# A change to a kernel

A Trainium2 kernel in Tile for eight cores. Each change is traced through the code before it is run; then its result is given, and at the end why.

## The inputs

From the reference program:

~~~python
D_MODEL = 1024
BATCH = 1
SEQ = 512
DEPTH = 1
ROPE_THETA = 500000.0
NORM_EPS = 1e-6
MLA_HEADS = 8
MLA_NOPE = 64
MLA_ROPE = 32
MLA_V = 64
KV_LORA = 4 * MLA_V
Q_LORA = 3 * KV_LORA
ATTN_Q_BLOCK = 128
MOBA_HEADS = 8
MOBA_HD = 64
MOBA_ROT = MOBA_HD // 4
MOBA_BLOCK = 256
MOBA_TOPK = 3
MOBA_Q_CHUNK = 32
N_GROUPS = 4
EXPERTS_PER_GROUP = 8
N_EXPERTS = N_GROUPS * EXPERTS_PER_GROUP
EXPERT_TOPK = 2
EXPERT_FF = 256
EXPERT_BLOCK = 256
IN_SPLITS = (Q_LORA, KV_LORA, MLA_ROPE,
             MOBA_HEADS * MOBA_HD, MOBA_HEADS * MOBA_HD, MOBA_HEADS * MOBA_HD,
             D_MODEL, D_MODEL)
IN_WIDTH = sum(IN_SPLITS)
kernel_name = 'hybrid_mla_moba_hmoe_block'
_drawn_inputs = setup_float32
def setup_float32(seed: int = 0) -> dict:
    key = jax.random.key(0)
    ks = jax.random.split(key, 20)
    f32 = jnp.float32
    L = DEPTH
    def dense(k, shape, fan_in):
        return jax.random.normal(k, shape, f32) * fan_in ** -0.5
    def gain(k, shape):
        return 1.0 + 0.02 * jax.random.normal(k, shape, f32)
    return {
        'x': jax.random.normal(ks[0], (BATCH, SEQ, D_MODEL), f32),
        'attn_norm': gain(ks[1], (L, D_MODEL)),
        'w_in': dense(ks[2], (L, D_MODEL, IN_WIDTH), D_MODEL),
        'q_norm': gain(ks[3], (L, Q_LORA)),
        'w_uq': dense(ks[4], (L, Q_LORA, MLA_HEADS * (MLA_NOPE + MLA_ROPE)), Q_LORA),
        'kv_norm': gain(ks[5], (L, KV_LORA)),
        'w_ukv': dense(ks[6], (L, KV_LORA, MLA_HEADS * (MLA_NOPE + MLA_V)), KV_LORA),
        'w_o_mla': dense(ks[7], (L, MLA_HEADS * MLA_V, D_MODEL), MLA_HEADS * MLA_V),
        'w_o_moba': dense(ks[8], (L, MOBA_HEADS * MOBA_HD, D_MODEL), MOBA_HEADS * MOBA_HD),
        'w_out': dense(ks[9], (L, D_MODEL, D_MODEL), D_MODEL),
        'ffn_norm': gain(ks[10], (L, D_MODEL)),
        'w_router_group': dense(ks[11], (L, D_MODEL, N_GROUPS), D_MODEL),
        'b_router_group': 0.01 * jax.random.normal(ks[12], (L, N_GROUPS), f32),
        'w_router_expert': dense(ks[13], (L, N_GROUPS, D_MODEL, EXPERTS_PER_GROUP), D_MODEL),
        'b_router_expert': 0.01 * jax.random.normal(ks[14], (L, N_GROUPS, EXPERTS_PER_GROUP), f32),
        'w_exp_gate': dense(ks[15], (L, N_EXPERTS, D_MODEL, EXPERT_FF), D_MODEL),
        'w_exp_up': dense(ks[16], (L, N_EXPERTS, D_MODEL, EXPERT_FF), D_MODEL),
        'w_exp_down': dense(ks[17], (L, N_EXPERTS, EXPERT_FF, D_MODEL), EXPERT_FF),
        'final_norm': gain(ks[18], (D_MODEL,)),
    }
def setup_float32(seed=0):
    import zlib
    import numpy as np
    out = dict(_drawn_inputs(seed))
    spreads = {}
    factors = {'attn_norm': 4.088,
     'q_norm': 5.575,
     'kv_norm': 8.0,
     'b_router_group': 27.408,
     'b_router_expert': 29.28,
     'final_norm': 8.433,
     'ffn_norm': 8.0}
    for name, (base, spread) in spreads.items():
        noise = np.random.default_rng([zlib.crc32(name.encode()), seed]).standard_normal(out[name].shape)
        drawn = base * np.exp(spread * noise) if base else spread * noise
        out[name] = jnp.asarray(drawn.astype(out[name].dtype))
    for name, factor in factors.items():
        out[name] = (out[name] * factor).astype(out[name].dtype)
    return out
def setup_inputs():
    return {k: jnp.asarray(v).astype(jnp.bfloat16) for k, v in setup_float32(0).items()}
~~~

## The kernel

This version passes the check below. Parts that the changes do not touch are left out, as marked.

~~~python
# ... lines 1 to 6 stand in the diff
ALU = mybir.AluOpType
ACT = mybir.ActivationFunctionType
AX = mybir.AxisListType
GROUP = [list(range(8))]
CAP = 64
BIG = 1e4
EPS = 1e-6
def input_shard_spec():
    ex = (None, ("core_a", "core_b", "hbm"), None, None)
    return {"w_exp_gate": ex, "w_exp_up": ex, "w_exp_down": ex}
def _rope(rot):
    half = rot // 2
    inv = np.power(np.float32(500000.0), -np.arange(half, dtype=np.float32) / np.float32(half)).astype(np.float32)
    ang = np.arange(512, dtype=np.float32)[:, None] * inv[None, :]
    return np.cos(ang).astype(np.float32), np.sin(ang).astype(np.float32)
def _tables():
    c, s = _rope(32)
    ct, st = c.T, s.T
    cc = np.concatenate([ct, ct])
    ss = np.concatenate([-st, st])
    scale = np.float32(96 ** -0.5)
    tabq = np.ones((96, 512), np.float32)
    tabq[64:] = cc
    tabq *= scale
    tab = np.zeros((3, 128, 512), np.float32)
    tab[0, 0:96] = tabq
    tab[1] = np.concatenate([ss] * 4) * scale
    tab[2, 64:96] = cc
    tab[2, 96:128] = ss
    cm, sm = _rope(16)
    tabm = np.stack([cm, sm], 1).reshape(4, 128, 16).transpose(1, 0, 2).reshape(128, 64)
# ... lines 38 to 40 left out
    mod32 = (i[:, None] % 32 == i[None, :] % 32).astype(np.float32)
    cst = np.concatenate([np.broadcast_to(np.arange(CAP, dtype=np.float32) - np.float32(BIG), (128, CAP)), tabm, mod32, np.broadcast_to(np.arange(1, 9, dtype=np.float32) * CAP, (128, 8))], 1)
# ... lines 43 to 48 left out
        ],
        1,
    ).astype(ml_dtypes.bfloat16)
    return tab, np.ascontiguousarray(cst, np.float32), np.ascontiguousarray(cstb)
ORDER = """
c0 rxsq c1 rxv c2 rxs c3 wkr0 c4 c5 c6 wkr1 c7 kr zg0 zg1 swc0@G zh0 wa0@PE1 zl0 zh1 q00 zsq zl1 q01 wa1@PE0 psq swc1@G wa2@PE0 q11 rcc kr1 q10 rcp
sw0 wa3@PE0 prow swc2@G q20 rc sw1 tq kr2 zs2 q21 pq0 zh2 kr3 sw2 zl2 pk0 wm1@V kv0 wm0@G kv1 qs wmh1 pq1 x0 pqa pk1@A x1 wml1@G xc0@V wmh0 x2 pk4
xc1@A m00 pk3@V pk2@V x3 wml0@V e1 m10 xc2@V m01 xc3@V m20 m11 e1x e1w rxm kah wg0@G qah m21 kal@V ev1 qal@V ev0 pv ev2 rope0 vmh0 S3 vah vml0 wg1@V
wgh0 pt0 mx3 wgl0@G m30 wgh1 val S1 ex3 m31 mx1 kmh0 qmh0 rc3 wgl1@G kc00@A T3 kml0 ev3 S2 qml0 ex1 rope1 cp3@A T1 S0 mx2 vmh1 cp1@A pt1 vml1 kc10@V
rc1 ex2 mx0 pv3 S5 kmh1 ob3 qmh1 rc2 T2 kc01@V ex0 mx5 pv1 S4 cp2@A qml1 T0 g00 ob1 ex5 g10 cp0@V rc0 pv2 kml1 pv0 g01 rc5 ob2 kc11@A T5 ob0 g02 mx4
om0 cp5@V ex4 pv5 rc4 S7 oh0 ob5 ol0 S6 mx7 g11 os0 g03 g12 mx6 ex7 g04 g13 g05 ex6 rc7 T7 g14 rc6 cp7@A T4 T6 cp4@V g15 cp6@A pv7 g16 ob7 g06 g17 pv4
pv6 g07 ob4 g18 ob6 g08 g19 om1 g110 oh1 g09 g111 g010 ol1 g112 g011 os1 g113 g012 g114 g013 g115 g014 gs1 g015 gs0 gsend
# ... lines 61 to 74 stand in the diff
    def op(self, name, eng, dur, deps=(), fn=None, uses=(), rel=0.0, lat=0.2, alt=None):
        deps = deps.split() if isinstance(deps, str) else list(deps)
        self.ops[name] = dict(name=name, eng=eng, dur=dur, deps=deps, fn=fn, uses=uses.split() if uses else [], rel=rel, lat=lat, alt=alt or {})
    def run(self, order):
        for w in order.split():
            name, _, e = w.partition("@")
            o = self.ops[name]
            if o["fn"] is not None:
                o["fn"](e or o["eng"]) if o["alt"] else o["fn"]()
def kernel(tc, ins, outs):
    nc = tc.nc
    out = outs[0]
    V, A, G, T, SP = nc.vector, nc.scalar, nc.gpsimd, nc.tensor, nc.sync
# ... lines 88 to 92 left out
    with tc.sbuf_pool(name="sb", bufs=1) as sb, tc.psum_pool(name="ps", bufs=1) as ps:
        def st(shape, dt=F32, name=None, **kw):
            return sb.tile(shape, dt, name=name, **kw)
        def bank(name, dt=F32, tag="a", bufs=2, n=512):
            return ps.tile([128, n], dt, name=name, tag=tag, bufs=3 if tag == "s" else bufs)
        def after(d, first):
            tc.add_manual_dep(
                d.ins,
                first.ins.name,
# ... lines 102 to 104 left out
        def bulk(out_ap, in_ap, depth=3, dep=None):
            d = SP.dma_start(out=out_ap, in_=in_ap)
            if len(chain) >= depth:
                after(d, chain[-depth])
            if dep is not None:
                after(d, dep)
            chain.append(d)
# ... lines 112 to 115 left out
        def exchange(dst, src, **kw):
            with tc.collective(replica_groups=GROUP, shared_outs=[dst], sems=1) as cc:
                (recv,) = cc.sems
                inc = cc.remote_dma_broadcast_einops(kw.pop("dst_view", dst), src, remote_sem=recv, **kw)
                cc.wait_inc(recv, inc, acquire=[dst])
        def powm(dst, src):
            G.tensor_tensor(out=dst, in0=src, in1=mhalf[0 : src.shape[0], 0 : src.shape[1]], op=ALU.pow)
        w_in = ins["w_in"][0].rearrange("(k p) n -> p k n", p=128)
        cstb = st([128, 512], BF16, "cstb")
        identb, maskb, trib = cstb[:, 0:128], cstb[:, 128:256], cstb[:, 256:512]
# ... lines 126 to 128 left out
        A.dma_start(out=cstb[:], in_=cstb_d[:, :])
        A.dma_start(out=gvr[0:8], in_=ins["attn_norm"][0].rearrange("(k p) -> k p", p=128))
        A.dma_start(out=gvr[8:14], in_=ins["q_norm"][0].rearrange("(k p) -> k p", p=128))
        A.dma_start(out=gvr[14:16], in_=ins["kv_norm"][0].rearrange("(k p) -> k p", p=128))
        pid = SP.partition_id()
        bulk(xo[:], ins["x"][0, bass.ds(pid * 64, 64), :], depth=4)
        for q in range(8):
            bulk(wc[:, q], w_in[:, q, 0:1056], depth=4)
# ... lines 137 to 141 left out
        wuq_in = ins["w_uq"][0].rearrange("(b p) n -> p b n", p=128)
        bulk(wuq[:, 0:2], wuq_in[:, 0:2], depth=4)
        bulk(wukv[:], ins["w_ukv"][0].rearrange("(b p) n -> p b n", p=128), depth=4)
        bulk(wuq[:, 2:4], wuq_in[:, 2:4], depth=4)
        bulk(tab[:], tab_d[:, :, bass.ds(pid * 64, 64)].rearrange("a p t -> p a t"), depth=4)
        bulk(wuq[:, 4:6], wuq_in[:, 4:6], depth=4)
        wm = st([128, 8, 192], BF16, "wm", tag="u16")
        for q in range(3):
            bulk(wm[:, :, 64 * q : 64 * q + 64], w_in[:, :, bass.ds(pid * 64 + (1056 + 512 * q), 64)], depth=4)
        xall = st([128, 4, 1024], BF16, "xall", tag="t8a")
        for j in range(4):
            bulk(xall[:, j], ins["x"][0, 128 * j : 128 * j + 128], depth=4)
        cst = st([128, cst_np.shape[1]], F32, "cst")
        iota, mod32, steps = cst[:, 0:64], cst[:, 128:256], cst[:, 256:263]
# ... lines 156 to 158 left out
        def load_gu(e):
            for g, nm in enumerate(("w_exp_gate", "w_exp_up")):
                for h in range(2):
                    bulk(wgu[:, e, g, 4 * h : 4 * h + 4], ins[nm][0, e].rearrange("(k p) f -> p k f", p=128)[:, 4 * h : 4 * h + 4])
        ms = tc.manual_schedule(engines={mybir.EngineType.PE, mybir.EngineType.DVE, mybir.EngineType.Activation, mybir.EngineType.Pool})
        ms.__enter__()
# ... lines 165 to 172 left out
        G.tensor_copy(out=identf, in_=identb)
        identh = st([128, 128], F16, "identh")
        G.tensor_copy(out=identh[:], in_=identb)
# ... lines 176 to 181 left out
        junk = st([128, 1024], BF16, "junk")
# ... lines 183 to 195 left out
        V.tensor_copy(out=gvf[:, 0:16], in_=pgv[:, 0:16])
# ... lines 197 to 206 left out
        cc1 = tc.collective(replica_groups=GROUP, shared_outs=[rv1[:], rx8[:]], sems=2)
        state = {"cc": cc1.__enter__()}
# ... lines 209 to 212 left out
            (A.copy if e == "A" else EN[e].tensor_copy)(out=out, in_=in_)
# ... lines 214 to 251 left out
        def rx_send():
            powm(rxo[:, 0:1], rxo[:, 3:4])
            state["incx"] = state["cc"].remote_dma_broadcast_einops(
                rx8[:].rearrange("p (r f) -> p r f", f=1), rxo[:, 0:1], remote_sem=state["cc"].sems[1], repeat="R p f -> S p R f"
# ... lines 256 to 271 left out
            op(f"zg{i}", "V", (0.2, 0.48)[i], "c7", lambda bs=bs: V.tensor_tensor(out=zg[:, bs], in0=pcv()[:, bs], in1=bc(gvf[:, 8 + bs.start : 8 + bs.stop], 64), op=ALU.mult), "pc:a")
        for i, bs in enumerate(zparts):
            op(f"zh{i}", "A", (0.2, 0.32, 0.2)[i], ("zg0", "zg1", "zs2")[i], lambda bs=bs: A.copy(out=zhl[:, bs, 0], in_=zg[:, bs]))
            op(f"zl{i}", "V", (0.2, 0.34, 0.2)[i], f"zh{i}", lambda bs=bs: V.tensor_tensor(out=zhl[:, bs, 1], in0=zg[:, bs], in1=zhl[:, bs, 0], op=ALU.subtract))
# ... lines 276 to 338 left out
            op(f"pq{g}", "V", 0.34, f"q2{g} tq", lambda g=g: V.tensor_tensor(out=pay[0:96, 4 * g : 4 * g + 4, 0:64], in0=pqv(g)[0:96], in1=bm(tq[0:96, 0], 4), op=ALU.mult), f"pq{g}:s")
# ... lines 340 to 347 left out
        gfn = st([128, 256], BF16, "gfn")
# ... lines 349 to 361 left out
        def e1_send():
            state["inc"] = state["cc"].remote_dma_broadcast_einops(
                rv1[:].rearrange("p a (r f) -> p a r f", r=8),
                pay[:].rearrange("p s (a f) -> p s a f", a=2),
                remote_sem=state["cc"].sems[0],
# ... lines 367 to 370 left out
        def e1_wait():
            cc = state["cc"]
            cc.wait_inc(cc.sems[1], state["incx"], acquire=[rx8[:]])
            cc.wait_inc(cc.sems[0], state["inc"], acquire=[rv1[:]])
# ... lines 375 to 389 left out
            op(f"wm{h}", "G", 1.42, [], lambda e, ks=ks: EN[e].tensor_tensor(out=wmf[:, ks], in0=wm[:, ks], in1=bc(gvf[:, ks], 192), op=ALU.mult), rel=27.1, alt=dict(G=1.42, V=0.87))
            op(f"wmh{h}", "A", 0.73, f"wm{h}", lambda ks=ks: A.copy(out=wmhl[:, ks, 0], in_=wmf[:, ks]))
            op(f"wml{h}", "V", 0.87, f"wmh{h}", lambda e, ks=ks: EN[e].tensor_tensor(out=wmhl[:, ks, 1], in0=wmf[:, ks], in1=wmhl[:, ks, 0], op=ALU.subtract), alt=dict(V=0.87, G=1.55))
# ... lines 393 to 448 left out
            op(f"qml{h}", "V", 0.34, f"qmh{h}", lambda h=h, cs=cs: V.scalar_tensor_tensor(out=qm[64:128, cs], in0=ptv(h, 0), scalar=0.125, in1=qm[0:64, cs], op0=ALU.mult, op1=ALU.subtract), u)
            op(f"kml{h}", "V", 0.34, f"kmh{h}", lambda h=h, cs=cs: V.tensor_tensor(out=km[0:64, 1, cs], in0=ptv(h, 1), in1=km[0:64, 0, cs], op=ALU.subtract), u)
# ... lines 451 to 453 left out
            op(f"vml{h}", "G", 0.38, f"vmh{h}", lambda js=js: G.tensor_tensor(out=vm[:, js, 1], in0=qk[:, js, 2], in1=vm[:, js, 0], op=ALU.subtract))
# ... lines 455 to 464 left out
        def do_s(t):
            hd, i = tiles[t]
            n, d = 128 * (i + 1), 128 * i
            S = psum(f"S{t}", "s")
# ... lines 469 to 472 left out
            for z, (qf, kf) in enumerate(tm):
                T.matmul(S[:, d:n], lhsT=qf(i), rhs=kf(d, n), start=z == 0, stop=False)
            T.matmul(S[:, d:n], lhsT=identb, rhs=maskb, start=False, stop=True)
        def do_x(t):
            n = 128 * (tiles[t][1] + 1)
            P = st([128, 512], F16, "P", bufs=3)
            A.activation(P[:, 0:n], psum(f"S{t}", "s")[:, 0:n], ACT.Exp, bias=nms[:, t, 0:1], accum_out=nms[:, t, 1:2])
# ... lines 480 to 494 left out
        def do_o(t):
            hd, i = tiles[t]
            V.tensor_scalar(out=ob[:, hd, i], in0=psum("po", "c")[:, 64 * t : 64 * t + 64], scalar1=nms[:, t, 1:2], scalar2=None, op0=ALU.mult)
        for t, (hd, i) in enumerate(tiles):
            n = 128 * (i + 1)
            if hd:
                hs = range(1 + (i > 1))
                sd = [f"{nm}{h}" for h in hs for nm in ("qml", "kc0", "kc1")]
                vd = [f"vml{h}" for h in hs]
# ... lines 504 to 506 left out
            op(f"S{t}", "PE", 0.0006 * (nt * n + 128) + 0.05, sd, lambda t=t: do_s(t), f"S{t}:s")
            op(f"mx{t}", "V", 0.07 + 0.00105 * n, f"S{t}", lambda t=t, n=n: V.tensor_reduce(out=nms[:, t, 0:1], in_=psum(f"S{t}", "s")[:, 0:n], axis=AX.X, op=ALU.max, negate=True), f"S{t}:s")
            op(f"ex{t}", "A", 0.24 + 0.00083 * n, f"mx{t}", lambda t=t: do_x(t), f"S{t}:s P{t}:P")
            op(f"rc{t}", "V", 0.07, f"ex{t}", lambda t=t: V.reciprocal(out=nms[:, t, 1:2], in_=nms[:, t, 1:2]))
            op(f"T{t}", "PE", 0.08 * (i + 1), f"ex{t}", lambda t=t: do_t(t), f"P{t}:P pT{t}:b")
            op(f"cp{t}", "V", 0.08 + 0.0005 * n, f"T{t}", lambda e, t=t: do_c(t, e), f"pT{t}:b PT{t}:PT", alt=dict(V=0.08 + 0.0005 * n, A=0.08 + 0.0008 * n))
            op(f"pv{t}", "PE", 0.07 * (i + 1), vd + [f"cp{t}"], lambda t=t: do_v(t), f"PT{t}:PT po:c")
# ... lines 514 to 518 left out
        for g in range(2):
            op(f"wg{g}", "G", 1.85, "e1w", lambda e, g=g: EN[e].tensor_tensor(out=wgf[:, g], in0=wgt[:, g], in1=bc(gvf[:, 0:8], 128), op=ALU.mult), rel=35.0 + 1.5 * g, alt=dict(G=1.85, V=1.14))
            op(f"wgh{g}", "A", 0.95, f"wg{g}", lambda g=g: A.copy(out=wghl[:, g, 0], in_=wgf[:, g]))
            op(f"wgl{g}", "G", 2.07, f"wgh{g}", lambda e, g=g: EN[e].tensor_tensor(out=wghl[:, g, 1], in0=wgf[:, g], in1=wghl[:, g, 0], op=ALU.subtract), alt=dict(G=2.07, V=1.14))
            for z in range(16):
                dz = [f"wg{'hl'[z // 8]}{g}"] + (["xc0", "xc1", "xc2", "xc3"] if z == 0 else [f"g{g}{z - 1}"])
                op(f"g{g}{z}", "PE", 0.27, dz, lambda z=z, g=g: gate_mm(16 * g + z), f"pg{g}:a")
# ... lines 526 to 536 left out
        def cc2():
            if "cc2" not in state:
                state["cc2m"] = tc.collective(replica_groups=GROUP, shared_outs=[rv2[:, 0], rv2[:, 1], rvg[:]], sems=3)
                state["cc2"] = state["cc2m"].__enter__()
            return state["cc2"]
        def o_send(a):
            state[f"i{a}"] = cc2().remote_dma_broadcast_einops(
                rv2[:, a].rearrange("p q s t -> p q (s t)"),
                pay2[:, a].rearrange("p r s t -> p r (s t)"),
                remote_sem=cc2().sems[a],
                rearrange="R (p q) S f -> S (R p) q f",
                sizes={"q": 4},
            )
        def g_send():
            state["ig"] = cc2().remote_dma_broadcast_einops(rvg[:], gsc[:], remote_sem=cc2().sems[2], rearrange="R p S a f -> S p R a f")
        for a in range(2):
            op(f"om{a}", "PE", 0.55, [f"ob{4 * a + i}" for i in range(4)], lambda a=a: o_mm(a), f"poT{a}:b")
            op(f"oh{a}", "A", 0.48, f"om{a}", lambda a=a: o_hi(a), f"poT{a}:b")
            op(f"ol{a}", "V", 0.6, f"oh{a}", lambda a=a: o_lo(a), f"poT{a}:b")
            op(f"os{a}", "G", 0.3, f"ol{a} e1w", lambda a=a: o_send(a))
        op("gsend", "G", 0.3, "gs0 gs1 e1w", g_send)
        pl_.run(ORDER)
        cc, i0, i1, ig, paid = state["cc2"], state["i0"], state["i1"], state["ig"], state["paid"]
        packed, wrn = state["packed1"], state["wrn"]
        woa = st([128, 4, 1024], BF16, "woa", tag="t9")
        wob = st([128, 4, 1024], BF16, "wob", tag="t8a")
        for w, nm in ((woa, "w_o_mla"), (wob, "w_o_moba")):
            for q in range(2):
                bulk(w[:, :, 512 * q : 512 * q + 512], ins[nm][0].rearrange("(p j) n -> p j n", j=4)[:, :, 512 * q : 512 * q + 512])
        wout = st([128, 8, 1024], BF16, "wout", tag="t16")
        for q in range(4):
            bulk(wout[:, 2 * q : 2 * q + 2], ins["w_out"][0].rearrange("(k p) n -> p k n", p=128)[:, 2 * q : 2 * q + 2])
# ... lines 569 to 574 stand in the diff
        wrhl = st([128, 2, 8, 36], BF16, "wrhl")
        def gf_mm():
            T.transpose(psum("zgf", "c", BF16, 1024)[:, 0:8], gvr2[:], identb[0:8, 0:8])
        def rw_mm():
            prw = psum("zrw", "b", BF16, 1024)
            for e in range(8):
                T.transpose(prw[:, 32 * e : 32 * e + 32], wrn[:, bass.ds(e, 128, step=8)], identb[0:32, 0:32])
            for g in range(4):
                T.transpose(prw[:, 256 + 8 * g : 264 + 8 * g], wrgn[:, bass.ds(g, 128, step=4)], identb[0:8, 0:8])
        def rw_v():
            prw = psum("zrw", "b")
            prwv = prw[:, 0:256].rearrange("p (e g k) -> p g k e", e=8, g=4)
            V.tensor_tensor(out=wrf[:, :, 0:4], in0=prw[:, 256:288].rearrange("p (g k) -> p k g", g=4), in1=bc(gvf[:, 16:24], 4), op=ALU.mult)
            for g in range(4):
                V.tensor_tensor(out=wrf[:, :, 4 + 8 * g : 12 + 8 * g], in0=prwv[:, g], in1=bc(gvf[:, 16:24], 8), op=ALU.mult)
        op("gfm", "PE", 0.11, [], gf_mm, "zgf:c")
        op("gfv", "V", 0.08, "gfm", lambda: V.tensor_copy(out=gvf[:, 16:24], in_=psum("zgf", "c")[:, 0:8]), "zgf:c")
        op("rwm", "PE", 0.6, [], rw_mm, "zrw:b*")
        op("rwv", "V", 0.66, "rwm gfv", rw_v, "zrw:b*")
        op("rwh", "A", 0.3, "rwv", lambda: A.copy(out=wrhl[:, 0], in_=wrf[:]))
        op("rwl", "G", 0.6, "rwh", lambda: G.tensor_tensor(out=wrhl[:, 1], in0=wrf[:], in1=wrhl[:, 0], op=ALU.subtract))
# ... lines 596 to 601 left out
        r1 = st([64, 4], F32, "r1")
        cc2m = state["cc2m"]
        op("w0", "G", 0.02, [], lambda: cc.wait_inc(cc.sems[0], i0, acquire=[rv2[:, 0]]), rel=56.0)
        op("w1", "G", 0.02, "w0", lambda: cc.wait_inc(cc.sems[1], i1, acquire=[rv2[:, 1]]), rel=57.0)
        def wg_wait():
            cc.wait_inc(cc.sems[2], ig, acquire=[rvg[:]])
            cc2m.__exit__(None, None, None)
        op("w2", "G", 0.02, "w1", wg_wait, rel=60.1)
# ... lines 610 to 617 left out
        def mx_v(a, h):
            bs = slice(4 * h, 4 * h + 4)
            V.scalar_tensor_tensor(out=mx[:, a, bs], in0=rvg[:, bs, a], scalar=1.0, in1=psum(f"zA{a}{h}", "s")[:, 0:256].rearrange("p (b t) -> p b t", b=4), op0=ALU.add, op1=ALU.mult)
        def px_mm(n, kh):
            for b in range(4 * n, 4 * n + 4):
                for k in range(4 * kh, 4 * kh + 4):
                    for s in range(2):
                        T.matmul(psum(f"zx{n}", "b")[:, 64 * (b % 4) : 64 * (b % 4) + 64], lhsT=wout[:, k, 128 * b : 128 * b + 128], rhs=mhl[:, k, s], start=k == 0 and b % 4 == 0 and s == 0, stop=k == 7 and s == 1, skip_group_check=True)
        def x1_v(n):
            bs = slice(4 * n, 4 * n + 4)
            V.scalar_tensor_tensor(out=x1T[:, bs], in0=psum(f"zx{n}", "b")[:, 0:256].rearrange("p (b t) -> p b t", b=4), scalar=0.5, in1=xT0[:, bs], op0=ALU.mult, op1=ALU.add)
# ... lines 629 to 635 left out
        for h in range(2):
            bs = slice(4 * h, 4 * h + 4)
            op(f"rg{h}", "V", 0.6, "w2", lambda h=h: V.tensor_tensor(out=rg(h), in0=rg(h), in1=bm(rc[:, 2], 8), op=ALU.mult))
            op(f"th{h}", "A", 0.52, f"rg{h}", lambda h=h: A.activation(rg(h), rg(h), ACT.Tanh, scale=0.5))
            for a in range(2):
                op(f"A{a}{h}", "PE", 1.07, f"w{a}", lambda a=a, h=h: pA_mm(a, h), f"zA{a}{h}:s*")
                op(f"mx{a}{h}", "V", 0.34, f"A{a}{h} th{h}", lambda a=a, h=h: mx_v(a, h), f"zA{a}{h}:s*")
            op(f"ma{h}", "V", 0.34, f"mx0{h} mx1{h}", lambda bs=bs: V.tensor_tensor(out=mx[:, 0, bs], in0=mx[:, 0, bs], in1=mx[:, 1, bs], op=ALU.add))
            op(f"mh{h}", "A", 0.31, f"ma{h}", lambda bs=bs: A.copy(out=mhl[:, bs, 0], in_=mx[:, 0, bs]))
            op(f"ml{h}", "V", 0.34, f"mh{h}", lambda bs=bs: V.tensor_tensor(out=mhl[:, bs, 1], in0=mx[:, 0, bs], in1=mhl[:, bs, 0], op=ALU.subtract))
        for n in range(2):
            bs, cs = slice(4 * n, 4 * n + 4), slice(512 * n, 512 * n + 512)
            for kh in range(2):
                op(f"x{n}{kh}", "PE", 1.07, [f"ml{kh}"] + ([f"x{n}0"] if kh else []), lambda n=n, kh=kh: px_mm(n, kh), f"zx{n}:b*")
            op(f"xv{n}", "V", 0.34, f"x{n}1", lambda n=n: x1_v(n), f"zx{n}:b*")
            op(f"xh{n}", "A", 0.31, f"xv{n}", lambda bs=bs: A.copy(out=x1hl[:, 0, bs], in_=x1T[:, bs]))
            op(f"xl{n}", "V", 0.34, f"xh{n}", lambda bs=bs: V.tensor_tensor(out=x1hl[:, 1, bs], in0=x1T[:, bs], in1=x1hl[:, 0, bs], op=ALU.subtract))
            op(f"xt{n}", "PE", 0.53, f"xv{n}", lambda n=n: xt_mm(n), f"zt{n}:s*")
            op(f"sq{n}", "A", 0.57, f"xt{n}", lambda n=n: A.activation(junk[0:64, 0:512], psum(f"zt{n}", "s")[0:64], ACT.Square, scale=1.0 / 32, accum_out=r1[:, n : n + 1]), f"zt{n}:s*")
            op(f"l{n}0", "PE", 0.2, [f"xh{n}", "rwl"] + (["l00"] if n else []), lambda n=n: l_mm(n, 0), "zl:c")
            op(f"l{n}1", "PE", 0.1, [f"xl{n}", "l00"] + (["l01", "l10"] if n else []), lambda n=n: l_mm(n, 1), "zl:c")
            op(f"t{n}", "V", 0.6, f"xt{n}", lambda n=n, cs=cs: V.tensor_tensor(out=tg[:, cs], in0=psum(f"zt{n}", "s")[0:64], in1=gff[:, cs], op=ALU.mult), f"zt{n}:s*")
        def r1_v():
            V.tensor_scalar(out=r1[:, 2:3], in0=r1[:, 0:1], scalar1=r1[:, 1:2], scalar2=EPS, op0=ALU.add, op1=ALU.add)
        op("r1", "V", 0.13, "sq0 sq1", r1_v)
        op("r1p", "G", 0.51, "r1", lambda: powm(r1[:, 3:4], r1[:, 2:3]))
        hf = st([64, 1024], BF16, "hf", tag="u15")
# ... lines 663 to 666 left out
        def cc3():
            if "cc3" not in state:
                state["cc3m"] = tc.collective(replica_groups=GROUP, shared_outs=[hall[:, :, 0:512], hall[:, :, 512:1024], Wl[:], Wall[:]], sems=4)
                state["cc3"] = state["cc3m"].__enter__()
            return state["cc3"]
        def hf_op(n, e):
            cs = slice(512 * n, 512 * n + 512)
            if e == "A":
                d = A.activation(hf[:, cs], tg[:, cs], ACT.Copy, scale=r1[:, 3:4])
            else:
                d = EN[e].tensor_scalar(out=hf[:, cs], in0=tg[:, cs], scalar1=r1[:, 3:4], scalar2=None, op0=ALU.mult)
            state["hfd"] = d
# ... lines 679 to 692 stand in the diff
        pen = st([64, 4], F32, "pen")
        em = st([64, 4, 8], F32, "em")
        emf = em[:].rearrange("p g e -> p (g e)")
        top = st([64, 8], F32, "top")
        ex = st([64, 32], F32, "ex")
        W = st([64, 32], F32, "W")
        gl = L[:, 0:4]
        op("L", "V", 0.17, "l11 r1p", lambda: V.scalar_tensor_tensor(out=L[:], in0=psum("zl", "c")[0:64, 0:36], scalar=r1[:, 3:4], in1=br[:], op0=ALU.mult, op1=ALU.add), "zl:c")
        op("gm", "V", 0.08, "L", lambda: V.tensor_reduce(out=sc[:, 0:1], in_=gl, axis=AX.X, op=ALU.max, negate=True))
        op("ge", "A", 0.3, "gm", lambda: A.activation(ge[:], gl, ACT.Exp, bias=sc[:, 0:1], accum_out=sc[:, 1:2]))
        op("pen", "V", 0.1, "gm", lambda: V.tensor_scalar(out=pen[:], in0=gl, scalar1=sc[:, 0:1], scalar2=0.0, op0=ALU.add, op1=ALU.is_lt))
        op("em", "V", 0.1, "pen", lambda: V.scalar_tensor_tensor(out=em[:], in0=bc(pen[:], 8), scalar=-1e30, in1=L[:, 4:36].rearrange("p (g e) -> p g e", g=4), op0=ALU.mult, op1=ALU.add))
        op("top", "V", 0.1, "em", lambda: V.max(top[:], emf))
        op("ed", "V", 0.1, "top", lambda: V.tensor_scalar(out=ex[:], in0=emf, scalar1=top[:, 0:1], scalar2=None, op0=ALU.subtract))
        op("ex", "A", 0.2, "ed", lambda: A.activation(ex[:], ex[:], ACT.Exp))
# ... lines 708 to 717 stand in the diff
            c3.wait_inc(c3.sems[k], state[("h0", "h1", "wi", "wai")[i]], acquire=[d])
# ... lines 719 to 732 stand in the diff
            op(f"x1l{n}", "V", 0.6, f"x1h{n}", lambda n=n, cs=cs: V.tensor_tensor(out=x1[:, 1, cs], in0=psum(f"zt{n}", "s")[0:64], in1=x1[:, 0, cs], op=ALU.subtract), f"zt{n}:s*")
        msk = st([128, 16], BF16, "msk")
        Wf = Wl[:].rearrange("p j e -> p (j e)")
        rk = st([128, 16], F32, "rk")
        sel = st([128, 4, 4, CAP], BF16, "sel", tag="u8")
        selw = st([128, 4, 4, CAP], BF16, "selw", tag="u9")
        XT = st([128, 8, 4 * CAP], BF16, "XT", tag="t8b")
        yb = st([128, 2, 1024], BF16, "yb", tag="uw1")
# ... lines 741 to 747 stand in the diff
                    T.matmul(psum("zk", "c")[:, 4 * j : 4 * j + 4], lhsT=trib[:, 0:128] if jj == j else trib[:, 128:256], rhs=msk[:, 4 * jj : 4 * jj + 4], start=jj == 0, stop=jj == j)
        op("msk", "V", 0.1, "wb2", lambda: V.tensor_scalar(out=msk[:], in0=Wf, scalar1=0.0, scalar2=None, op0=ALU.is_gt))
        op("zk", "PE", 0.28, "msk", rk_mm, "zk:c")
        op("rk", "V", 0.1, "zk", lambda: V.scalar_tensor_tensor(out=rk[:], in0=msk[:], scalar=-BIG, in1=psum("zk", "c")[:, 0:16], op0=ALU.mult, op1=ALU.add), "zk:c")
        for j in range(4):
            op(f"se{j}", "V", 0.34, "rk", lambda j=j: V.tensor_tensor(out=sel[:, j], in0=bm(iota, 4), in1=bc(rk[:, 4 * j : 4 * j + 4], CAP), op=ALU.is_equal))
            op(f"sw{j}", "V", 0.34, f"se{j}", lambda e, j=j: EN[e].tensor_tensor(out=selw[:, j], in0=sel[:, j], in1=bc(Wl[:, j], CAP), op=ALU.mult), alt=dict(V=0.34, G=0.55))
        def warm2(n):
# ... lines 756 to 762 stand in the diff
        def gu_mm(e, k):
            for m in range(4):
                T.matmul(psum(f"zg{e}", "s")[:, 64 * m : 64 * m + 64], lhsT=wgu[:, e, m // 2, k, 128 * (m % 2) : 128 * (m % 2) + 128], rhs=XT[:, k, CAP * e : CAP * e + CAP], start=k == 0 and m == 0, stop=k == 7, skip_group_check=True)
        for k in range(8):
            op(f"X{k}", "PE", 0.55, [f"se{j}" for j in range(4)] + [f"wb{k // 4}", "wm7"], lambda k=k: x_mm(k), f"zX{k}:b*")
            op(f"Xc{k}", "A", 0.27, f"X{k}", lambda e, k=k: copy(e, XT[:, k], psum(f"zX{k}", "b")[:, 0:256]), f"zX{k}:b*", alt=dict(A=0.27, V=0.34))
            for e in range(4):
                op(f"g{e}{k}", "PE", 0.135, [f"Xc{k}"] + ([f"g{e}{k - 1}"] if k else []), lambda e=e, k=k: gu_mm(e, k), f"zg{e}:s*")
        sls, acs = {}, {}
        def sl(e):
            return psum(f"zg{e}", "s")[:, 0:256].rearrange("p (m c) -> p m c", m=4)
        def silu_a(e):
            sls[e] = st([128, 2, CAP], F32, "silu", bufs=2)
            A.activation(sls[e][:], sl(e)[:, 0:2], ACT.Tanh, scale=0.5)
        def silu_v(e):
            V.scalar_tensor_tensor(out=sls[e][:], in0=sls[e][:], scalar=1.0, in1=sl(e)[:, 0:2], op0=ALU.add, op1=ALU.mult)
        def silu_w(e):
            acs[e] = st([128, 2, CAP], BF16, "actv", bufs=2)
            V.scalar_tensor_tensor(out=acs[e][:], in0=sls[e][:], scalar=0.5, in1=sl(e)[:, 2:4], op0=ALU.mult, op1=ALU.mult)
        def d_mm(e, n):
            s = e % 2
            for f in range(2):
                T.matmul(psum(f"zy{e // 2}{n}", "a")[64 * s : 64 * s + 64], lhsT=acs[e][:, f], rhs=wed[:, e, f, 512 * n : 512 * n + 512], start=f == 0, stop=f == 1)
        def pst_mm(p):
            for j in range(4):
                T.transpose(psum(f"zs{p}", "b", BF16, 1024)[:, 128 * j : 128 * j + 128], selw[:, j, 2 * p : 2 * p + 2].rearrange("p e c -> p (e c)"), identb)
        for e in range(4):
            op(f"sa{e}", "A", 0.17, f"g{e}7", lambda e=e: silu_a(e), f"zg{e}:s* Q{e}:Q")
            op(f"sv{e}", "V", 0.2, f"sa{e}", lambda e=e: silu_v(e), f"zg{e}:s* Q{e}:Q")
            op(f"sx{e}", "V", 0.2, f"sv{e}", lambda e=e: silu_w(e), f"zg{e}:s* Q{e}:Q R{e}:R")
            for n in range(2):
                op(f"d{e}{n}", "PE", 0.54, f"sx{e}", lambda e=e, n=n: d_mm(e, n), f"zy{e // 2}{n}:a* R{e}:R")
        for p in range(2):
            for n in range(2):
                op(f"y{p}{n}", "AV"[n], (0.48, 0.6)[n], f"d{2 * p}{n} d{2 * p + 1}{n}", lambda e, p=p, n=n: copy(e, yb[:, p, 512 * n : 512 * n + 512], psum(f"zy{p}{n}", "a")[:]), f"zy{p}{n}:a*", alt=dict(A=0.48, V=0.6))
            op(f"st{p}", "PE", 0.27, [f"sw{j}" for j in range(4)], lambda p=p: pst_mm(p), f"zs{p}:b*")
            op(f"sc{p}", "V", 0.33, f"st{p}", lambda e, p=p: copy(e, selT[:, p].rearrange("p j c -> p (j c)"), psum(f"zs{p}", "b")[:, 0:512]), f"zs{p}:b*", alt=dict(V=0.33, A=0.48))
# ... lines 800 to 805 left out
        def cn_v():
            V.tensor_reduce(out=cn[:, 0:1], in_=psum("zc", "c")[0:1, 0:32], axis=AX.X, op=ALU.max)
            V.tensor_scalar(out=cn[:, 8:15], in0=steps[0:1], scalar1=cn[:, 0:1], scalar2=None, op0=ALU.is_lt)
            V.tensor_reduce(out=cn[:, 1:2], in_=cn[:, 8:15], axis=AX.X, op=ALU.add)
            V.tensor_copy(out=cni[:], in_=cn[:, 1:2])
        op("ca", "V", 0.15, "wb3 rk X3", lambda: V.tensor_scalar(out=mska[:], in0=Wall[:], scalar1=0.0, scalar2=None, op0=ALU.is_gt))
        op("cm", "PE", 0.12, "ca", cn_mm, "zc:c")
        op("cv", "V", 0.6, "cm", cn_v, "zc:c")
        def send_parts(c4, dst, src, n, sem):
            inc = 0
            for q in range(4):
                inc += c4.remote_dma_broadcast_einops(
                    dst[32 * q : 32 * q + 32, n],
                    src[:, n::2, 256 * q : 256 * q + 256],
                    remote_sem=sem,
                    rearrange="R (S p) j f -> S (p j) R f",
                )
            return inc
        finx = st([128, 2, 2, 8, 256], BF16, "finx", tag="t16")
        fin, rvx = finx[:, 0], finx[:, 1]
        rv4 = st([128, 2, 8, 256], BF16, "rv4", tag="t9")
        yo = st([128, 2, 256], BF16, "yo")
        r2 = st([128, 2, 3], F32, "r2")
        def pp_mm(j, h, p):
            T.matmul(psum(f"zp{j}{h}", "s")[:], lhsT=selT[:, p, j], rhs=yb[:, p, 512 * h : 512 * h + 512], start=p == 0, stop=p == 1)
        def e4_send(n):
            if "cc4" not in state:
                state["cc4m"] = tc.collective(replica_groups=GROUP, shared_outs=[rv4[:, 0], rv4[:, 1]], sems=2)
                state["cc4"] = state["cc4m"].__enter__()
            state["i4"] = send_parts(state["cc4"], rv4, part, n, state["cc4"].sems[n])
        for j in range(4):
            for h in range(2):
# ... lines 838 to 844 stand in the diff
        pf = [bank(f"pf{n}", tag="cs"[n], bufs=1)[:, 0:256] for n in range(2)]
        for n in range(2):
            for q in range(4):
                for s in range(2):
                    T.matmul(pf[n][32 * q : 32 * q + 32], lhsT=identb[0:64, bass.ds(n, 32, step=2)], rhs=x1[:, s, 256 * q : 256 * q + 256], start=s == 0, stop=False, skip_group_check=True)
        for n in range(2):
# ... lines 851 to 856 stand in the diff
            G.memset(extra[:], 0.0)
            rk2 = st([128, 16], F32, "rk2")
            V.tensor_copy(out=rk2[:], in_=rk[:])
            rke = st([128, 2, 4], F32, "rke")
            sel2 = st([128, 4, 2, CAP], BF16, "sel2", tag="u12")
            xe = st([64, 1024], BF16, "xe", tag="u6")
            xeT = st([128, 8, CAP], BF16, "xeT", tag="u3")
            ge_ = st([64, 2, 256], F32, "gact", tag="u4")
            ae = st([64, 256], BF16, "ae")
            aeT = st([128, 2, CAP], BF16, "aeT")
            ye = st([64, 1024], BF16, "ye", tag="u11")
            selT2 = st([64, 4, 128], BF16, "selT2", tag="u15")
            with tc.For_i(0, rounds, 1):
                V.tensor_scalar(out=rk2[:], in0=rk2[:], scalar1=-float(CAP), scalar2=None, op0=ALU.add)
                with tc.For_i(0, 4, 1) as e:
# ... lines 872 to 874 left out
                    V.tensor_tensor(out=sel2[:, :, 1], in0=sel2[:, :, 0], in1=bc(rke[:, 1], CAP), op=ALU.mult)
                    for h in range(2):
                        pX = bank(f"pXe{h}", tag="b")
# ... lines 878 to 880 left out
                    pXT = bank("pXTe", BF16, tag="a", n=1024)
                    for k in range(8):
                        T.transpose(pXT[:, 64 * k : 64 * k + 64], xe[:, 128 * k : 128 * k + 128], identb[0:64, 0:64])
                    V.tensor_copy(out=xeT[:], in_=pXT[:, 0:512].rearrange("p (k c) -> p k c", k=8))
                    pge = bank("pge", tag="b")
                    for k in range(8):
                        T.matmul(pge[0:64], lhsT=xeT[:, k], rhs=wgu[:, bass.ds(e, 1), :, k].rearrange("p o g f -> p (o g) f"), start=k == 0, stop=k == 7)
                    A.activation(ge_[:, 0], pge[0:64, 0:256], ACT.Tanh, scale=0.5)
                    V.scalar_tensor_tensor(out=ge_[:, 1], in0=ge_[:, 0], scalar=1.0, in1=pge[0:64, 0:256], op0=ALU.add, op1=ALU.mult)
                    V.scalar_tensor_tensor(out=ae[:], in0=ge_[:, 1], scalar=0.5, in1=pge[0:64, 256:512], op0=ALU.mult, op1=ALU.mult)
                    pae = bank("pae", BF16, tag="a", n=1024)
                    for f in range(2):
                        T.transpose(pae[:, 64 * f : 64 * f + 64], ae[:, 128 * f : 128 * f + 128], identb[0:64, 0:64])
                    V.tensor_copy(out=aeT[:], in_=pae[:, 0:128].rearrange("p (f c) -> p f c", f=2))
                    for h in range(2):
                        pye = bank(f"pye{h}", tag="b")
                        for f in range(2):
                            T.matmul(pye[0:64], lhsT=aeT[:, f], rhs=wed[:, bass.ds(e, 1), f, 512 * h : 512 * h + 512].rearrange("p o f -> p (o f)"), start=f == 0, stop=f == 1)
                        V.tensor_copy(out=ye[:, 512 * h : 512 * h + 512], in_=pye[0:64])
                    pse = bank("pse", BF16, tag="a", n=1024)
                    for j in range(4):
                        T.transpose(pse[0:64, 128 * j : 128 * j + 128], sel2[:, j, 1], identb)
                    V.tensor_copy(out=selT2[:], in_=pse[0:64, 0:512].rearrange("p (j c) -> p j c", j=4))
                    for j in range(4):
                        for h in range(2):
                            pp = bank(f"ppx{j}{h}", tag="b")
                            T.matmul(pp[:], lhsT=selT2[:, j], rhs=ye[:, 512 * h : 512 * h + 512], start=True, stop=True)
                            eh = extra[:, j, 512 * h : 512 * h + 512]
                            V.tensor_tensor(out=eh, in0=pp[:], in1=eh, op=ALU.add)
            with tc.collective(replica_groups=GROUP, shared_outs=[rvx], sems=1) as cc:
                inc = sum(send_parts(cc, rvx, extra, n, cc.sems[0]) for n in range(2))
                cc.wait_inc(cc.sems[0], inc, acquire=[rvx])
            pxx = bank("pxx", tag="b")
# ... lines 914 to 935 stand in the diff
                (SP if q % 2 else A).dma_start(out=ov[n, q], in_=fin[32 * q : 32 * q + 32, n])
~~~

## The check

Each version is built for the chip and then run in the instruction-level simulator with its race detector on. The run must end, and the outputs must be finite and agree with the reference within bounds. A version can fail by a data race, a semaphore race, a deadlock, NaN or inf, wrong values, a read of memory that it has not written, or a refusal by the build. The simulator fills memory that was never written with NaN and refuses most reads of bytes that still belong to an earlier tile. Tile gives a tile its slot at its first write; tiles of one tag take their slots in the order in which the code first writes them, while other ready work may be reordered; a deadlock over slots is found when the kernel is built.

## Change 1, to the kernel above

~~~diff
--- before.py
+++ after.py
@@ -1,6 +1,7 @@
 import ml_dtypes
 import numpy as np
 from concourse import bass, mybir
+from concourse.replica_groups import get_cc_xor_peer_info
 F32 = mybir.dt.float32
 F16 = mybir.dt.float16
 BF16 = mybir.dt.bfloat16
@@ -61,14 +62,14 @@
 """
 TAGS = {"pxo": "b", "psq": "a", "prow": "b", "px1": "a", "pm1": "b", "px2": "s", "px3": "s", "pv": "s", "pt1": "a", "pT0": "s", "S1": "a", "pT1": "a", "pT2": "s", "S3": "b", "pT3": "s", "S4": "a", "pT4": "a", "S5": "b", "pT5": "a", "S6": "a", "pT6": "s", "S7": "a", "pT7": "a", "pg0": "b", "pg1": "s", "poT0": "s"}
 ORDER2 = """
-gfm rwm gfv w0 w1 A00 rwv rwh rwl A10 w2 rg0 rg1 th0 A11 th1 mx00 mx10 ma0 A01 mx11 mh0 ml0 mx01 x10 ma1 mh1 x00 ml1 x11 x01 xv1 xh1 xt1 xl1 xv0 sq1
-wm0@PE0 xt0 xh0 t1 sq0 l00 l10 xl0 r1 t0 l01 r1p l11 wm1@PE0 L hf0@A gm wm2@PE3 pen em ge top hs0 ed hf1@A rg_ ex hs1 wm3@PE3 tt xz rs_ W x1h1 ws x1h0
-x1l1 wm4@PE0 wm5@PE1 wa2 wb2 msk x1l0 wa0 wb0 zk wm6@PE4 rk se1 se2 sw1@G wm7@PE2 se3 se0 sw2@G wa1 X1 wb1 sw3@G X6 wb3 Xc1@V sw0@G X4 Xc6@V st0 Xc4@V
-st1 X0 sc0@V sc1@V X3 Xc0@A X7 ca Xc3@A g00 X5 Xc7@V g01 X2 Xc5@A g30 g20 Xc2@V g31 g10 g21 g11 g32 g02 g33 g03 g34 g04 g35 g05 g36 g06 g37 g07 g22
-sa3 g12 sa0 g23 sv3 g13 g24 sv0 g14 sx3 g25 g15 sx0 g26 g16 d31 g17 d01 sa1 sv1 d30 g27 d00 sx1 sa2 sv2 d11 sx2 d10 y01@A d21 y00@V p010 y11@V d20
-p000 y10@A p011 p200 o01@V p210 p001 p201 o00@A p211 o20@V p300 o21@A p110 p310 p100 fin p311 p101 o31@V p111 o10@A p301 o11@V cm o30@A cv fin1
+gfm rwm gfv w0 w1 A00 rwv rwh rwl A10 w2 rg0 rg1 th0 A11 th1 mx00 mx10 ma0 A01 mx11 mh0 ml0 mx01 x10 ma1 mh1 x00 ml1 x11 x01 xv1 xh1 xt1 xl1 xv0
+wm0@PE0 sq1 xt0 xh0 t1 sq0 l00 l10 xl0 r1 t0 l01 r1p l11 wm1@PE0 L hf0@A hf1@V wm2@PE5 gm pen ge hs0 em top ed rg_ ex tt rs_ W x1h0 ws wm3@PE3 hs1 wl
+x1h1 x1l0 wa0 wb0 wa2 wb2 msk x1l1 zk wm4@PE1 rk wm5@PE1 se3 wm6@PE3 se1 sw3@G wa1 se2 wm7@PE1 se0 wb1 sw1@G wa3 sw0@V X1 wb3 sw2@G X4 Xc1@V X2 Xc4@A
+X5 Xc2@A X6 Xc5@V X0 Xc6@A X3 Xc0@A X7 ca Xc3@A g00 g10 Xc7@V g01 g11 g02 g12 g03 g13 g04 g14 g05 g15 g06 g16 g07 g17 g20 sa0 g30 sa1 g21 sv0 g31 g22
+sv1 g32 sx0 g23 g33 sx1 g24 d00 g34 d10 g25 g35 y00@A g26 g36 g27 g37 d11 sa2 sa3 sv2 d01 sv3 st0 sx3 y01@A st1 sx2 d30 sc0@V sc1@V d31 d21 p210 y11@V
+p000 d20 p010 y10@V p200 p011 p211 o01@V p001 o21@A p201 o00@V p100 o20@A cm p300 cv p101 fin p301 o10@A p110 p310 o30@A p111 p311 o11@V o31@A fin1
 """
-TAGS.update({"zrw": "a", "zA00": "b", "zA10": "b", "zA11": "a", "zx0": "a", "zx1": "a", "zt1": "a", "zX0": "a", "zg2": "b", "zg3": "a", "zX2": "a", "zX3": "s", "zX4": "s", "zX5": "s", "zX6": "a", "zy01": "s", "zy11": "s", "zs0": "s", "zs1": "a", "zp00": "b", "zp10": "b", "zp11": "a", "zp20": "b", "zp30": "a", "zp31": "b"})
+TAGS.update({"zrw": "s", "zA00": "b", "zA11": "a", "zx0": "s", "zt0": "b", "zx1": "a", "zt1": "b", "zw": "s", "zX0": "a", "zg2": "b", "zX2": "a", "zX3": "s", "zX7": "s", "zy11": "b", "zs0": "s", "zp01": "b", "zp11": "b", "zp20": "a", "zp21": "b", "zp30": "b", "zp31": "a"})
 class Plan:
     def __init__(self):
         self.ops = {}
@@ -569,6 +570,8 @@
         wed = st([128, 4, 2, 1024], BF16, "wed")
         for e in range(4):
             load_gu(e)
+        for i in range(7):
+            bulk(wed[:, i // 2, i % 2], ins["w_exp_down"][0, i // 2, 128 * (i % 2) : 128 * (i % 2) + 128])
         p2 = Plan()
         op = p2.op
         wrf = st([128, 8, 36], F32, "wrf")
@@ -679,14 +682,9 @@
         def h_send(n):
             cs = slice(512 * n, 512 * n + 512)
             state[f"h{n}"] = cc3().remote_dma_broadcast_einops(hall[:, :, cs], hf[:, cs], remote_sem=cc3().sems[n], repeat="R (p j) f -> S (R p) j f", sizes={"j": 4})
-            state["hs"] = state.get("hs", 0) + 1
-            if state["hs"] == 2:
-                for e in range(4):
-                    for f in range(2):
-                        bulk(wed[:, e, f], ins["w_exp_down"][0, e, 128 * f : 128 * f + 128], dep=state["hfd"])
         for n in range(2):
-            op(f"hf{n}", "A", 0.5, f"r1p t{n}", lambda e, n=n: hf_op(n, e), alt=dict(A=0.5, V=0.34))
-            op(f"hs{n}", "G", 0.15, [f"hf{n}", "w2"], lambda n=n: h_send(n), lat=2.9 + 1.0 * n)
+            op(f"hf{n}", "A", 0.5, f"r1p t{n}", lambda e, n=n: hf_op(n, e), alt=dict(A=0.62, V=0.34))
+            op(f"hs{n}", "G", 0.15, [f"hf{n}", ("w2", "ws")[n]], lambda n=n: h_send(n), lat=2.3)
         L = st([64, 36], F32, "L")
         sc = st([64, 16], F32, "sc")
         ge = st([64, 4], F32, "ge")
@@ -708,10 +706,14 @@
         op("tt", "V", 0.12, "ex", lambda: V.scalar_tensor_tensor(out=W[:], in0=emf, scalar=top[:, 1:2], in1=ex[:], op0=ALU.is_ge, op1=ALU.mult, accum_out=sc[:, 2:3]))
         op("rg_", "V", 0.08, "ge", lambda: V.reciprocal(out=sc[:, 3:4], in_=sc[:, 1:2]))
         op("rs_", "V", 0.08, "tt", lambda: V.reciprocal(out=sc[:, 4:5], in_=sc[:, 2:3]))
-        op("W", "V", 0.15, "rs_ rg_", lambda: V.tensor_scalar(out=W[:], in0=W[:], scalar1=sc[:, 4:5], scalar2=sc[:, 3:4], op0=ALU.mult, op1=ALU.mult))
+        op("W", "V", 0.15, "rs_ rg_", lambda: w_op())
+        def w_op():
+            state["Wd"] = V.tensor_scalar(out=W[:], in0=W[:], scalar1=sc[:, 4:5], scalar2=sc[:, 3:4], op0=ALU.mult, op1=ALU.mult)
         def w_send():
             state["wi"] = cc3().remote_dma_broadcast_einops(Wl[:], W[:], remote_sem=cc3().sems[2], rearrange="R (p j) (S e) -> S (R p) j e", sizes={"j": 4})
+        def wa_send():
             state["wai"] = cc3().remote_dma_broadcast_einops(Wall[:], W[:], remote_sem=cc3().sems[3], repeat="R (p j) f -> S (R p) j f", sizes={"j": 4})
+            bulk(wed[:, 3, 1], ins["w_exp_down"][0, 3, 128:256], dep=state["Wd"])
         def w3(i):
             c3 = cc3()
             k, d = ((0, hall[:, :, 0:512]), (1, hall[:, :, 512:1024]), (2, Wl[:]), (3, Wall[:]))[i]
@@ -719,14 +721,11 @@
         def w3x():
             w3(3)
             state["cc3m"].__exit__(None, None, None)
-        op("ws", "G", 0.2, "W w2", w_send, lat=0.8)
-        op("wa0", "X", 0.0, "hs0", None, lat=0.0)
-        op("wa1", "X", 0.0, "hs1", None, lat=0.0)
-        op("wa2", "X", 0.0, "ws", None, lat=0.0)
-        op("wb0", "G", 0.02, "wa0", lambda: w3(0), lat=0.05)
-        op("wb1", "G", 0.02, "wa1", lambda: w3(1), lat=0.05)
-        op("wb2", "G", 0.02, "wa2", lambda: w3(2), lat=0.05)
-        op("wb3", "G", 0.02, "wb0 wb1 wb2", w3x, lat=0.4)
+        op("ws", "G", 0.2, "W w2 hs0", w_send, lat=0.95)
+        op("wl", "G", 0.2, "hs1", wa_send, lat=2.6)
+        for i, d in enumerate(("hs0", "hs1", "ws", "wl")):
+            op(f"wa{i}", "X", 0.0, d, None, lat=0.0)
+            op(f"wb{i}", "G", 0.02, f"wa{i} wl", (lambda: w3x()) if i == 3 else (lambda i=i: w3(i)), lat=0.05)
         for n in range(2):
             cs = slice(512 * n, 512 * n + 512)
             op(f"x1h{n}", "A", 0.5, "W", lambda n=n, cs=cs: A.copy(out=x1[:, 0, cs], in_=psum(f"zt{n}", "s")[0:64]), f"zt{n}:s*")
@@ -741,7 +740,6 @@
         selT = st([128, 2, 4, 128], BF16, "selT", tag="u10")
         part = st([128, 4, 1024], BF16, "part", tag="t8d")
         xtra = st([128, 2, 256], BF16, "xtra")
-        op("xz", "G", 0.5, "hs1", lambda: G.memset(xtra[:], 0.0))
         def rk_mm():
             for j in range(4):
                 for jj in range(j + 1):
@@ -756,7 +754,7 @@
             for _ in range(n):
                 T.matmul(psum("zw", "a")[:], lhsT=identb, rhs=cstb[:], start=True, stop=True)
         for i, d in enumerate(("xt1", "l11", "L", "top", "W", "ws", "wb2", "zk")):
-            op(f"wm{i}", "PE2", 0.54, [d] + ([f"wm{i - 1}"] if i else []), lambda e: warm2(int(e[2:])), "zw:a*", alt={f"PE{n}": 0.02 + 0.262 * n for n in range(5)})
+            op(f"wm{i}", "PE2", 0.54, [d] + ([f"wm{i - 1}"] if i else []), lambda e: warm2(int(e[2:])), "zw:a*", alt={f"PE{n}": 0.02 + 0.262 * n for n in range(7)})
         def x_mm(k):
             for j in range(4):
                 T.matmul(psum(f"zX{k}", "b")[:, 0:256], lhsT=hall[:, j, 128 * k : 128 * k + 128], rhs=sel[:, j].rearrange("p e c -> p (e c)"), start=j == 0, stop=j == 3)
@@ -838,7 +836,7 @@
                 for p in range(2):
                     op(f"p{j}{h}{p}", "PE", 0.27, [f"y{p}{h}", f"sc{p}"] + ([f"p{j}{h}0"] if p else []), lambda j=j, h=h, p=p: pp_mm(j, h, p), f"zp{j}{h}:s*")
                 op(f"o{j}{h}", "AV"[h], (0.48, 0.6)[h], f"p{j}{h}1", lambda e, j=j, h=h: copy(e, part[:, j, 512 * h : 512 * h + 512], psum(f"zp{j}{h}", "s")[:]), f"zp{j}{h}:s*", alt=dict(A=0.48, V=0.6))
-        op("fin", "G", 0.3, [f"o{j}{h}" for j in (0, 2) for h in range(2)] + ["wb3"], lambda: e4_send(0))
+        op("fin", "G", 0.3, [f"o{j}{h}" for j in (0, 2) for h in range(2)] + ["wb0", "wb1", "wb2", "wb3"], lambda: e4_send(0))
         op("fin1", "G", 0.3, [f"o{j}{h}" for j in (1, 3) for h in range(2)] + ["fin"], lambda: e4_send(1))
         p2.run(ORDER2)
         c4 = state["cc4"]
@@ -851,6 +849,27 @@
             c4.wait_inc(c4.sems[n], state["i4"], acquire=[rv4[:, n]])
         state["cc4m"].__exit__(None, None, None)
         ms.__exit__(None, None, None)
+        pr2 = bank("pr2", tag="s")
+        def finish(n):
+            A.activation(junk[:, 0:256], pf[n], ACT.Square, scale=1.0 / 32, accum_out=r2[:, n, 0:1])
+            T.matmul(pr2[:, n : n + 1], lhsT=mod32, rhs=r2[:, n, 0:1], start=True, stop=True)
+            V.tensor_scalar(out=r2[:, n, 1:2], in0=pr2[:, n : n + 1], scalar1=EPS, scalar2=None, op0=ALU.add)
+            powm(r2[:, n, 2:3], r2[:, n, 1:2])
+            V.scalar_tensor_tensor(out=yo[:, n], in0=pf[n], scalar=r2[:, n, 2:3], in1=gfn[:], op0=ALU.mult, op1=ALU.mult)
+        cc5 = tc.collective(replica_groups=GROUP, shared_outs=[fin[:, 0], fin[:, 1]], sems=2)
+        cc = cc5.__enter__()
+        for n in range(2):
+            for r in range(8):
+                T.matmul(pf[n], lhsT=identb, rhs=rv4[:, n, r], start=False, stop=r == 7, skip_group_check=True)
+            finish(n)
+            for arm in tc.SwitchCoreId([mybir.EngineType.Pool], n=128):
+                rank = arm.logical % 8
+                peers = [get_cc_xor_peer_info(arm.logical - rank + r, r) for r in range(8)]
+                me = peers[rank]
+                cc.remote_dma(fin[:, n, rank], yo[:, n], remote_sem=cc.sems[n], pid=me.peer_pid, routing_id=me.peer_routing_id, dma_engine_mask=me.peer_dma_mask)
+                if rank == 0:
+                    cc.wait_inc(cc.sems[n], sum(p.peer_dma_mask.bit_count() for p in peers), acquire=[fin[:, n]])
+        cc5.__exit__(None, None, None)
         rounds = nc.values_load(cni[0:1, 0:1], min_val=0, max_val=7)
         with tc.If(rounds > 0):
             extra = st([128, 4, 1024], BF16, "extra", tag="t8a")
@@ -914,22 +933,12 @@
             for r in range(8):
                 T.matmul(pxx[:], lhsT=identb, rhs=rvx[:, :, r], start=r == 0, stop=r == 7)
             V.tensor_copy(out=xtra[:].rearrange("p n f -> p (n f)"), in_=pxx[:])
-        cc5 = tc.collective(replica_groups=GROUP, shared_outs=[fin[:, 0], fin[:, 1]], sems=2)
-        cc = cc5.__enter__()
-        pr2 = bank("pr2", tag="b")
-        for n in range(2):
-            T.matmul(pf[n], lhsT=identb, rhs=xtra[:, n], start=False, stop=False, skip_group_check=True)
-            for r in range(8):
-                T.matmul(pf[n], lhsT=identb, rhs=rv4[:, n, r], start=False, stop=r == 7, skip_group_check=True)
-            A.activation(junk[:, 0:256], pf[n], ACT.Square, scale=1.0 / 32, accum_out=r2[:, n, 0:1])
-            T.matmul(pr2[:, n : n + 1], lhsT=mod32, rhs=r2[:, n, 0:1], start=True, stop=True)
-            V.tensor_scalar(out=r2[:, n, 1:2], in0=pr2[:, n : n + 1], scalar1=EPS, scalar2=None, op0=ALU.add)
-            powm(r2[:, n, 2:3], r2[:, n, 1:2])
-            V.scalar_tensor_tensor(out=yo[:, n], in0=pf[n], scalar=r2[:, n, 2:3], in1=gfn[:], op0=ALU.mult, op1=ALU.mult)
-            inc = cc.remote_dma_broadcast_einops(fin[:, n], yo[:, n], remote_sem=cc.sems[n], repeat="R p f -> S p R f")
-        for n in range(2):
-            cc.wait_inc(cc.sems[n], inc, acquire=[fin[:, n]])
-        cc5.__exit__(None, None, None)
+            with tc.collective(replica_groups=GROUP, shared_outs=[fin[:, 0], fin[:, 1]], sems=1) as cc:
+                for n in range(2):
+                    T.matmul(pf[n], lhsT=identb, rhs=xtra[:, n], start=False, stop=True, skip_group_check=True)
+                    finish(n)
+                    inc = cc.remote_dma_broadcast_einops(fin[:, n], yo[:, n], remote_sem=cc.sems[0], repeat="R p f -> S p R f")
+                cc.wait_inc(cc.sems[0], 2 * inc, acquire=[fin[:, 0], fin[:, 1]])
         ov = out[0].rearrange("(r m n) (q f) -> n q m r f", r=8, n=2, q=4)
         for n in range(2):
             for q in range(4):
~~~

### Trace

1. The diff, hunk by hunk.
- Import of `get_cc_xor_peer_info`.
- `ORDER2` and `TAGS` are rewritten: the issue order of plan two, and the PSUM tags of the `z*` tiles (`zrw`, `zx0`, `zw` to s; `zt0`, `zt1` to b; others).
- Seven of the eight `wed` loads move to just after `load_gu`; `h_send` loses its loads.
- `hs1` also depends on `ws`.
- `W` becomes `w_op`, which records `state["Wd"]`; `wa_send` sends `Wall` and loads `wed[:, 3, 1]`.
- The waits `wb0..wb3` now also depend on `wl`.
- The memset of `xtra` is removed.
- `wm*` allows counts up to 6.
- `fin` names all four waits.
- The final reduction moves before the overflow `If`, with `pr2` on tag s. The broadcast of `yo` into `fin` becomes `SwitchCoreId` with `remote_dma`, with a wait under `rank == 0`.
- The overflow arm adds `xtra`, repeats `finish` and broadcasts again.

2. `wed`: does every half arrive? `for i in range(7)` gives (0,0), (0,1), (1,0), ..., (3,0). `wa_send` loads (3,1). That makes eight halves, each once. `dep=state["Wd"]` needs `W` traced earlier, and the order is `W x1h0 ws wm3@PE3 hs1 wl`, so the key exists. `w_op` is defined after the lambda that names it but before `p2.run`. `wed` has no tag, so the earlier loads evict nothing. This closes.

3. The collective `cc3`: does any wait precede its send, or the exit precede a wait? Sends are issued `hs0`, `ws`, `hs1`, `wl`. Waits are `wb0`, `wb2`, `wb1`, `wb3`, and `wb3` alone calls `__exit__`. `wb1` stands before `wb3`. Each wait has its own semaphore, 0 to 3, with its own increment. `X1` reads the first half after `wb0`; `X4` reads the second half after `wb1`. `wb3` no longer depends on the others by name, but all are Pool instructions in this written order. `fin` follows all four.

4. PSUM tag s, three slots (`bank` sets `bufs=3`). First writes: `zrw`, `zA10`, `zA01`, `zx0`, `zw`, `zX3`, `zX7`, `zg0`, `zg1`, `zg3`, `zs0`, `zp00`, `zp10`. `zx0` takes the slot of `zrw`, freed by `rwv`. `zw` takes that of `zA10`, freed by `mx10`, which stands well before `wm2@PE5`, the first warm-up that writes. `zX3` and `zX7` use freed slots. `g10` needs a fourth slot after `zX3`, `zX7`, `zg0`; `Xc3@A` is before it. `g30` needs the one of `zX7`; `Xc7@V` is before it. `st0` follows `sx0` and `sx1`. No cycle appears.

5. Tag b, two slots: `zA00`, `zt1`, `zt0`, `zX1`, `zX4`, `zX5`, `zX6`, `zg2`, `zs1`, `zy11`, `zp21`, `zp01`, `zp30`, `zp11`. `zt0` replaces `zA00` after `mx00`. `zX1` and `zX4` need both `zt` tiles freed; `x1l0` and `x1l1` both precede `X1`. `X5` follows `Xc1`, `X6` follows `Xc4`. `d31` needs the slot of `zg2`, freed by `sx2`, which is before `d30`. `p210` follows `sc1`; `p010` follows `y11`; `p300` follows `o21`; `p110` follows `o01`. Closed.

6. Tag a: `zA11`, `zx1`, `zX2`, `zX0`, `zy00`, `zy01`, `zy10`, `zp20`, `zp31`. `d30` follows `y00`; `p200` follows `y01`; `p310` follows `y10`. The two `actv` buffers: writes go `sx0 sx1 sx3 sx2`. `sx3` and `sx2` replace the buffers of experts 0 and 1, whose readers `d00`, `d01`, `d10` and `d11` all stand before them. `silu` likewise: `sa2` and `sa3` follow `sx0` and `sx1`. No deadlock.

7. `pf`: does accumulation survive the move? The identity matmuls have `start=s == 0` per 32-partition group, so the bits of those quadrants are set. The eight `rv4` matmuls have `start=False` and add. `pr2` is another tile and so another bank; its `start=True` clears only its own bank by the Trainium skill's PSUM page. In the arm `xtra` is added with `start=False`, and no start has intervened, so the sum is correct. The removed memset of `xtra` leaves one reader, in the same arm as `V.tensor_copy(out=xtra[:]...)`. Closed.

8. The new exchange: who receives? For a core of rank k, `peers = [get_cc_xor_peer_info(arm.logical - rank + r, r) ...]` and `me = peers[rank]`. With base 0, `peers[3]` is core 3 with XOR 3, which by the name is core 0; `peers[7]` is core 7 XOR 7, core 0 again; `peers[0]` is core 0 XOR 0. So every core addresses rank 0 of its group. The wait agrees: only `if rank == 0` waits, for the sum of the eight senders' mask counts. Semaphore n is used once per loop trip, so each count is met by its own eight sends. On rank 0 the eight slots `fin[:, n, rank]` are filled and awaited. No hang or semaphore race shows there.

9. What do ranks 1 to 7 hold in `fin`? Before, `repeat="R p f -> S p R f"` filled the slots on every core, and every core waited. Now the single `remote_dma` per arm has core 0 as destination. On core 3 no instruction, local or remote, writes `fin[:, n, r]` for any r. The broadcast inside `tc.If(rounds > 0)` would fill it everywhere, but only when some expert overflows 64 tokens; with `rounds` 0 it is skipped.

10. Is `fin` read on those ranks? The last line, `(SP if q % 2 else A).dma_start(out=ov[n, q], in_=fin[32 * q : 32 * q + 32, n])`, stands in the plain n and q loops, outside any arm of `SwitchCoreId` and after the `If`. All eight cores run it. `finx` has tag `t16`, shared with `wout`: `[128, 8, 1024]` bf16 is 16384 bytes a partition, and `finx` is 2·2·8·256·2 = 16384 bytes. So on ranks 1 to 7 the DMA reads bytes last written by the `wout` loads, under another tile's name. The stated check refuses such a read.

11. Could overflow save it? 512 tokens with two experts of eight in one chosen group give an average of 32 an expert. A load above 64 needs twice the average; group biases scaled by 27.408 may skew groups, so `rounds > 0` is possible. The arm would then fill `fin` on all ranks. That depends on values which cannot be computed here.

12. Could the check look only at rank 0's output? The rank-0 gather looks as if it assumes so. Even then the other ranks execute the DMA read. Whether entering the collective with `fin` in `shared_outs` counts as taking the bytes is not settled by the printed lines.

13. Weighing. Plan order, PSUM slots, weight loads and accumulation close. The fault met first is the output DMA on ranks 1 to 7, reading `fin` bytes which nobody wrote there and which belonged to `wout`. It occurs on every schedule whenever the overflow arm is skipped. The forecast is a refused read of stale bytes; a pass remains possible if overflow runs or if the other ranks' reads are not examined.

Verdict before the run: it reads memory that it has not written, or goes out of bounds (chance of passing: 36 in 100).

### Result

The version read memory that it had not written, or went out of bounds.

~~~text
concourse.bass_interp.WorkerFailure: Worker process crashed during simulation: 2 (exit code 1), 3 (exit code 1), 4 (exit code 1), 5 (exit code 1), 6 (exit code 1), 7 (exit code 1), 8 (exit code 1)
Worker 2 raised RuntimeError: Attempt to read data for sbuf tensor finx_1083 (id: 120) accessed memory that's potentially conflicting with
- wout_1021 (line 96, id: 85)
(The other workers' errors are in this exception's `raised`, and on stderr.)
~~~

## Why change 1 failed

Another version passed the same check. Against the failing version:

~~~diff
--- before.py
+++ after.py
@@ -940,6 +940,8 @@
                     inc = cc.remote_dma_broadcast_einops(fin[:, n], yo[:, n], remote_sem=cc.sems[0], repeat="R p f -> S p R f")
                 cc.wait_inc(cc.sems[0], 2 * inc, acquire=[fin[:, 0], fin[:, 1]])
         ov = out[0].rearrange("(r m n) (q f) -> n q m r f", r=8, n=2, q=4)
-        for n in range(2):
-            for q in range(4):
-                (SP if q % 2 else A).dma_start(out=ov[n, q], in_=fin[32 * q : 32 * q + 32, n])
+        for arm in tc.SwitchCoreId([mybir.EngineType.SP, mybir.EngineType.Activation], n=128):
+            if arm.logical % 8 == 0:
+                for n in range(2):
+                    for q in range(4):
+                        (SP if q % 2 else A).dma_start(out=ov[n, q], in_=fin[32 * q : 32 * q + 32, n])
~~~

The new exchange sends `yo` to one core per group. For rank k, `peers[k]` is `get_cc_xor_peer_info(arm.logical - rank + k, k)`, core k XOR k, that is rank 0, so each core's `remote_dma` writes `fin[:, n, rank]` on rank 0 alone. The broadcast that filled `fin` on all eight cores now stands only inside `tc.If(rounds > 0)`. The output loop `(SP if q % 2 else A).dma_start(out=ov[n, q], in_=fin[...])` still runs on every core.

`finx` and `wout` share tag `t16`, 16384 bytes a partition each. On the other ranks nothing had written `fin`, so the DMA read bytes still owned by `wout`. The message names that pair, and seven workers, 2 to 8, crashed; worker 1, likely rank 0, is not listed. The deciding rule, that a read of an earlier tile's bytes is refused, is the check's and shows in the message.

The earlier kernel was protected by the unconditional broadcast with its waits. The repair wraps the loop in `tc.SwitchCoreId` with `if arm.logical % 8 == 0`, so only the core that received data reads it. That cures the read.

By the code, a chip would copy old `wout` bytes into `out` on seven cores; whether those copies of `out` are used is not printed.

The trace in hindsight. The forecast was right. Step 8 decided it by working out that the XOR of a core with its own rank gives rank 0; steps 9 and 10 followed it to the unguarded output DMA and to tag `t16`, whose 16384 bytes recount correctly for both tiles.

One aside is false. Step 3 calls the four waits Pool instructions in written order, but by default `cc.wait_inc` only declares a count and executes nothing; later accesses of the buffers in `acquire` wait for it. The forecast does not rest on this.

The result settles the doubt of step 12: entering the collective with `fin` in `shared_outs` did not take the bytes over from `wout`, and the other ranks' reads were examined. It also settles step 11 as far as the seven crashed cores go: no broadcast had filled their `fin` before the read. Step 8 read the XOR rule from the function's name, a guess that the seven crashes and the repair's rank-0 guard fit.

To carry over. When a broadcast to all cores becomes a send to one, check that every later read of the destination, output DMAs included, runs only on the core that receives; a fill that remains only inside a conditional does not cover the other cores when it is skipped.
